# Hybrid convolution-attention layer with shared and routed mixture-of-experts feed-forward

A Trainium2 kernel in raw Bass, and a series of changes to it. Each change is traced through the code, then its result is given.

The kernel runs in two phases over eight tiles of 128 tokens. In the first phase PE projects each tile in five groups through two banks of `psP`, ACT copies the groups out, DVE forms a gated short convolution and the normalised queries and keys, and PE, ACT and DVE compute windowed attention in `psW`, the output projection and the router. SP moves the tiles, the shifted convolution rows in `u1` and `u2` and the weights, while Pool computes reciprocal square roots, stores rows and scatters routing slots into a DRAM `table`. In the second phase the shared expert loads rows and stores its results into the output, then the routed jobs gather rows and add theirs into the output or into `x1_dram`, which is added to the output last; both apply gate, up and down matrices. Each engine runs its own instruction stream, and counted semaphores, mostly a fixed number of increments per tile or job, order one engine after another.

## The inputs

The reference program's inputs, by name, type and shape:

~~~text
x: float32 [1, 1024, 1024]
mix_norm_w: float32 [1, 1024]
w_in: float32 [1, 1024, 2304]
conv_w: float32 [1, 3, 512]
q_norm_w: float32 [1, 64]
k_norm_w: float32 [1, 64]
sinks: float32 [1, 8]
conv_out_norm_w: float32 [1, 512]
attn_out_norm_w: float32 [1, 512]
w_out: float32 [1, 1024, 1024]
ffn_norm_w: float32 [1, 1024]
w_router: float32 [1, 1024, 64]
router_bias: float32 [1, 64]
w_exp_gate: float32 [1, 64, 1024, 256]
w_exp_up: float32 [1, 64, 1024, 256]
w_exp_down: float32 [1, 64, 256, 1024]
w_sh_gate: float32 [1, 1024, 256]
w_sh_up: float32 [1, 1024, 256]
w_sh_down: float32 [1, 256, 1024]
~~~

## The kernel

This version passes the check below. Parts that the changes do not touch are left out, as marked.

~~~python
from contextlib import ExitStack
import concourse.bass as bass
from concourse import mybir
F32 = mybir.dt.float32
BF16 = mybir.dt.bfloat16
I32 = mybir.dt.int32
ALU = mybir.AluOpType
ACT = mybir.ActivationFunctionType
AX = mybir.AxisListType
P = 128
EPS = 1e-6
BIG = 1e30
SCALE_ROUTED = 2.5
class Tile:
    def __init__(self, t):
        self.t, self.par, self.buf, self.use = t, t % 2, (t + 1) % 3, t // 3 + 1
        self.rows = slice(t * P, (t + 1) * P)
def hymba_moe(nc, x, mix_norm_w, w_in, conv_w, q_norm_w, k_norm_w, sinks, conv_out_norm_w, attn_out_norm_w,
              w_out, ffn_norm_w, w_router, router_bias, w_exp_gate, w_exp_up, w_exp_down, w_sh_gate, w_sh_up,
              w_sh_down, out):
    S, D = x.shape[1], x.shape[2]
    DC = conv_w.shape[2]
    HD = q_norm_w.shape[1]
    NH = sinks.shape[1]
    DA = NH * HD
    DIN = w_in.shape[2]
    DKV = (DIN - 3 * DC - DA) // 2
    NKV = DKV // HD
    HP = NH // NKV
    NE = w_router.shape[2]
    FE = w_exp_gate.shape[3]
    NG, TOPG, TOPK = 8, 4, 8
    EG = NE // NG
    NT = S // P
    KT = D // P
    FT = FE // P
    assert NT == 8 and KT == 8 and NKV == 2 and DC == DA == 512 and FT == 2
    HB = P // 2
    JMAX = S * TOPK // P + NE // 2
    JT = JMAX + 6
    MIN_JOBS = S * TOPK // P
    NSLOT = 4
    NSH = NT
    SLOTW = 3 * KT * FE
    x2, out2 = x[0], out[0]
    mixw_d, convw_d = mix_norm_w[0], conv_w[0]
    with ExitStack() as ctx:
        def sb(name, shape, dt=F32):
            return ctx.enter_context(nc.sbuf_tensor(name, shape, dt))
        def sem(name):
            return ctx.enter_context(nc.semaphore(name))
        xn_dram = nc.dram_tensor("xn_dram", [S, D], F32).ap()
        x1_dram = nc.dram_tensor("x1_dram", [S, D], F32).ap()
        table = nc.dram_tensor("slot_table", [NE * S, 2], F32).ap()
        psP = ctx.enter_context(nc.psum_tensor("psP", [P, 2, 512], F32))
        psT = ctx.enter_context(nc.psum_tensor("psT", [P, 8, 128], F32))
        psW = ctx.enter_context(nc.psum_tensor("psW", [P, 4, 512], F32))
        WIN = KT * DIN
        wts = sb("wts", [P, WIN + KT * D])
        w_in_sb = wts[:, 0:WIN].rearrange("p (k n) -> p k n", k=KT)
        w_out_sb = wts[:, WIN:WIN + KT * D].rearrange("p (k n) -> p k n", k=KT)
        assert WIN == 3 * SLOTW and KT * D >= SLOTW
        ident = sb("ident", [P, P])
        minus_half = sb("minus_half", [P, 16])
        ones_bf = sb("ones_bf", [P, P], BF16)
        tri_bf = sb("tri_bf", [P, P], BF16)
        upper_bf = sb("upper_bf", [NE, 2 * NE], BF16)
        gtri = sb("gtri", [P, NG, NG])
        bias = sb("bias", [P, NH, 2 * P])
        iota_j = sb("iota_j", [NE, 2 * JT])
        mixw = sb("mixw", [P, KT])
        outw = sb("outw", [P, KT])
        qw = sb("qw", [P, 1])
        kw = sb("kw", [P, 1])
        sink = sb("sink", [P, NH])
        convw = sb("convw", [P, 3, DC])
        ffnw = sb("ffnw", [P, D])
        rbias = sb("rbias", [P, NE])
        wr = sb("wr", [P, KT, NE])
        zrow = sb("zrow", [2, DC])
        one_col = sb("one_col", [P, 1])
        AREA = 14 * 1024
        area = sb("area", [P, AREA])
        at = [0]
        def cut(words):
            at[0] += words
            assert at[0] <= AREA
            return area[:, at[0] - words:at[0]]
# ... lines 89 to 93 left out
        yT = xnT = cut(D).rearrange("p (k n) -> p k n", k=KT)
        ys = cut(DC + DA)
        y_conv, y_attn = ys[:, 0:DC], ys[:, DC:DC + DA]
        c_sb, h_sb, b_sb, q_sb = cut(DC), cut(DC), cut(DC), cut(DA)
        u1, u2 = cut(DC), cut(DC)
        setup = pT.rearrange("p h k -> p (h k)")
        dist_i = setup[:, 0:2 * P].bitcast(I32)
# ... lines 101 to 105 left out
        kv_sb = sb("kv_sb", [P, 2, 2 * DKV])
        u_sb = c_sb
        kn = sb("kn", [P, DKV])
        qT = sb("qT", [P, HP, P])
        kT = sb("kT", [P, 2, P])
# ... lines 111 to 152 left out
        GUW = KT * FE
# ... lines 154 to 179 left out
        s_wout_ld = sem("wout_ld")
        s_init_st = sem("init_st")
        s_u_st = sem("u_st")
        s_u_ld = sem("u_ld")
        s_xn_st = sem("xn_st")
        x1_st = [sem(f"x1_st{b}") for b in range(2)]
# ... lines 186 to 188 left out
        s_txn = sem("txn")
        s_tqk = sem("tqk")
        s_ty = sem("ty")
        s_scores = sem("scores")
# ... lines 193 to 249 left out
        r_ld = [sem(f"r_ld{b}") for b in range(2)]
        sh_st = [sem(f"sh_st{b}") for b in range(2)]
        win_ld = [sem(f"win_ld_{g}") for g in ("c", "h", "b", "q", "kv")]
        gu_ld = [sem(f"gu_ld{b}") for b in range(NSLOT)]
# ... lines 254 to 256 left out
        N_CONST = 11
        GROUPS = [("c", DC, DC), ("h", 2 * DC, DC), ("b", 0, DC), ("q", 3 * DC, DA), ("kv", 3 * DC + DA, 2 * DKV)]
        NGR = len(GROUPS)
        N_RT = NG + 17
        N_SL = 5
        CD = 13
        J_TAB = 3
        tiles = [Tile(t) for t in range(NT)]
        def front(step):
            for T in tiles:
                N = tiles[T.t + 1] if T.t + 1 < NT else None
                NN = tiles[T.t + 2] if T.t + 2 < NT else None
                step(T, N, NN, tiles[T.t - 1] if T.t else None)
# ... lines 270 to 284 left out
        def carry(eng):
            eng.sem_inc(carried[eng.engine], 1)
        def bc(ap, shape):
            return ap.to_broadcast(shape)
        block = ctx.enter_context(nc.Block())
        @block.sync
        def _(sp):
            def load_x(T):
                sp.dma_start(x_sb[:, T.buf], x2[T.rows, :]).then_inc(x_ld[T.buf], 16)
            load_x(tiles[0])
            for g, (_, c0, n) in enumerate(GROUPS):
                sp.dma_start(w_in_sb[:, :, c0:c0 + n], w_in[0].rearrange("(k p) n -> p k n", p=P)[:, :, c0:c0 + n]) \
                  .then_inc(win_ld[g], 16)
                if g == 2:
                    sp.wait_ge(s_const_pool, 15)
            load_x(tiles[1])
            sp.dma_start(w_out_sb, w_out[0].rearrange("(k p) n -> p k n", p=P)).then_inc(s_wout_ld, 16)
            load_x(tiles[2])
            sp.wait_ge(s_const_dve, 5)
            sp.dma_start(table.rearrange("(p q j) c -> p q (j c)", p=P, q=NE * S // (P * P)),
                         bc(tabT[:, 0:P, :].rearrange("p j c -> p (j c)").unsqueeze(1), [P, NE * S // (P * P), 2 * P])) \
              .then_inc(s_init_st, 16)
            def shift_u(T):
                sp.wait_ge(s_u_ready, T.t + 1)
                if T.t:
                    sp.wait_ge(s_conv, T.t * 6)
                    sp.wait_ge(s_u_st, T.t * 16)
                sp.dma_start(u1[1:P, :], u_sb[0:P - 1, :]).then_inc(s_u_ld, 16)
                sp.dma_start(u2[2:P, :], u_sb[0:P - 2, :]).then_inc(s_u_ld, 16)
                sp.dma_start(u1[0:1, :], zrow[1:2, :]).then_inc(s_u_ld, 16)
                sp.dma_start(u2[0:2, :], zrow[:, :]).then_inc(s_u_ld, 16)
                sp.wait_ge(s_u_ld, (T.t + 1) * 64)
                if T.t + 1 < NT:
                    sp.dma_start(zrow[:, :], u_sb[P - 2:P, :]).then_inc(s_u_st, 16)
            shift_u(tiles[0])
            def step(T, N, NN, B):
                if B and NN:
                    sp.wait_ge(x1_st[B.par], (B.t // 2 + 1) * 16)
                    sp.wait_ge(s_xn_ready, T.t * 3)
                    load_x(NN)
                if N:
                    shift_u(N)
            front(step)
            def load_gu(slot, gate, up):
                w = wts[:, slot * SLOTW:slot * SLOTW + 2 * GUW]
                sp.dma_start(w[:, 0:GUW], gate.rearrange("(p k) f -> p (k f)", k=KT)).then_inc(gu_ld[slot], 16)
                sp.dma_start(w[:, GUW:2 * GUW], up.rearrange("(p k) f -> p (k f)", k=KT)).then_inc(gu_ld[slot], 16)
            def load_dn(slot, down):
                w = wts[:, slot * SLOTW + 2 * GUW:(slot + 1) * SLOTW]
                sp.dma_start(w, down.rearrange("(p k) f -> p (k f)", k=FT)).then_inc(dn_ld[slot], 16)
            def load_w(slot, gate, up, down):
                load_gu(slot, gate, up)
                load_dn(slot, down)
            sp.wait_ge(s_proj, NT * NGR)
            load_w(0, w_sh_gate[0], w_sh_up[0], w_sh_down[0])
            load_w(1, w_exp_gate[0, 0], w_exp_up[0, 0], w_exp_down[0, 0])
            load_w(2, w_exp_gate[0, 1], w_exp_up[0, 1], w_exp_down[0, 1])
            def shared_rows(j, par):
                sp.dma_start(xg[:, par], xn_dram[bass.ds(j * P, P), :]).then_inc(r_ld[par], 16)
# ... lines 344 to 352 left out
            def shared_out(j, par):
                sp.wait_ge(s_y_ready, j + 1)
                sp.dma_start(out2[bass.ds(j * P, P), :], ysb[:, par]).then_inc(sh_st[par], 16)
            for j in range(NSH):
                if j + 2 < NSH:
# ... lines 358 to 361 left out
            def expert(w, e):
                return w[0, bass.ds(e, 1)].rearrange("a k f -> (a k) f")
# ... lines 364 to 382 left out
        def _(pool):
            def const(dst, src):
                pool.dma_start(dst, src, allow_slow_non_contiguous=True).then_inc(s_const_ld, 16)
            pool.dma_start(mixw[:, :], mix_norm_w[0].rearrange("(k p) -> p k", p=P),
                           allow_slow_non_contiguous=True).then_inc(s_mixw_ld, 16)
            nc.gpsimd.memset(minus_half[:, :], -0.5).then_inc(s_const_pool, 1)
            nc.gpsimd.memset(ident[:, :], 0.0).then_inc(s_const_pool, 1)
            pool.wait_ge(s_const_pool, 2)
            nc.gpsimd.affine_select(out=ident[:, :], in_=ident[:, :], compare_op=ALU.not_equal, fill=1.0, base=0,
                                    pattern=[[-1, P]], channel_multiplier=1).then_inc(s_const_pool, 1)
            def rsqrt(out_, in_, n, sem_, before):
                pool.wait_ge(sem_, before)
                nc.gpsimd.tensor_tensor(out_, in_, minus_half[:, 0:n], ALU.pow).then_inc(sem_, 1)
            def rsqrt_x(T):
                rsqrt(st_x[:, 2:3], st_x[:, 1:2], 1, s_x_rms, T.t * 2 + 1)
# ... lines 398 to 422 left out
            nc.gpsimd.iota(dist_i, pattern=[[-P, 2], [-1, P]], base=P, channel_multiplier=1) \
                .then_inc(s_const_pool, 1)
            nc.gpsimd.iota(iota_ji, pattern=[[1, 2], [2, JT]], base=0, channel_multiplier=0).then_inc(s_const_pool, 1)
            nc.gpsimd.iota(eo_i, pattern=[[S, NE]], base=0, channel_multiplier=0).then_inc(s_const_pool, 1)
            nc.gpsimd.iota(tok_i[:, :, :], pattern=[[P, NT], [0, 8]], base=0, channel_multiplier=1) \
                .then_inc(s_const_pool, 1)
            def store(T):
                pool.wait_ge(s_xn_ready, (T.t + 1) * 3)
                pool.dma_start(xn_dram[T.rows, :], xn).then_inc(s_xn_st, 16)
                pool.dma_start(x1_dram[T.rows, :], x_sb[:, T.buf]).then_inc(x1_st[T.par], 16)
            def rsqrt_qk(T):
                rsqrt(st_q[:, 2, :], st_q[:, 1, :], NH + NKV, s_qk_norm, T.t * 8 + 5)
            def rsqrt_yc(T):
                rsqrt(st_y[:, 2, 0:1], st_y[:, 1, 0:1], 1, s_yc_rms, T.t * 2 + 1)
            def rsqrt_ya(T):
                rsqrt(st_y[:, 2, 1:2], st_y[:, 1, 1:2], 1, s_ya_rms, T.t * 2 + 1)
            def rsqrt_xn(T):
                rsqrt(st_n[:, 2:3], st_n[:, 1:2], 1, s_xn_ready, T.t * 3 + 1)
            def scatter_slots(t):
                if t == 0:
                    pool.wait_ge(s_init_st, 16)
                if t + 3 < NT:
                    pool.wait_ge(s_u_ld, 64 * (t + 4))
                pool.wait_ge(s_slots, N_SL * (t + 1))
                for j in range(8):
                    n = t * 8 + j
                    pool.indirect_dma_start(out=table[:, :],
                                            out_offset=bass.IndirectOffsetOnAxis(ap=slot_i[:, n:n + 1], axis=0),
                                            in_=pay[:, t, j, :], in_offset=None).then_inc(s_sc_tab, 16)
            rsqrt_qk(tiles[0])
            rsqrt_x(tiles[1])
            rsqrt_yc(tiles[0])
            def step(T, N, NN, B):
                if B:
                    rsqrt_xn(B)
                    store(B)
                if T.t >= 2:
                    scatter_slots(T.t - 2)
                rsqrt_ya(T)
                if N:
                    rsqrt_qk(N)
                if NN:
                    rsqrt_x(NN)
                if N:
                    rsqrt_yc(N)
# ... lines 468 to 473 left out
            pool.wait_ge(s_jobrow, 4)
            for b in range(2):
                pool.indirect_dma_start(out=tabT[0:JMAX, b * HB:(b + 1) * HB, :].rearrange("p j c -> p (j c)"),
                                        out_offset=None, in_=table.rearrange("(r j) c -> r (j c)", j=HB),
                                        in_offset=bass.IndirectOffsetOnAxis(ap=jobrow_i[:, b:b + 1], axis=0),
                                        bounds_check=NE * S // HB - 1, oob_is_err=False).then_inc(s_jobs_ld, 16)
            def gather(j, par, copies):
                pool.wait_ge(s_xg_t, j - 1)
                nc.gpsimd.tensor_copy(gidx[:, par:par + 1], tab_i[:, bass.ds(j - NSH, 1)]).then_inc(s_idx_cp, 1)
                pool.wait_ge(s_idx_cp, copies + 1)
                carry(pool)
                pool.indirect_dma_start(out=xg[:, par], out_offset=None, in_=xn_dram[:, :],
                                        in_offset=bass.IndirectOffsetOnAxis(ap=gidx[:, par:par + 1], axis=0),
                                        bounds_check=S - 1, oob_is_err=False).then_inc(g_ld[par], 16)
            def scatter(j, par, copies):
                nc.gpsimd.tensor_copy(sidx[0][:, par:par + 1], tab_i[0:HB, bass.ds(j - NSH, 1)]).then_inc(s_idx_cp, 1)
                nc.gpsimd.tensor_copy(sidx[1][:, par:par + 1], tabB_i[:, bass.ds(j - NSH, 1)]).then_inc(s_idx_cp, 1)
                pool.wait_ge(s_idx_cp, copies + 2)
                pool.wait_ge(s_y_ready, j + 1)
                for b in range(2):
                    pool.wait_ge(sh_st[b], 8 * NSH)
                for b in range(2):
                    r = slice(b * HB, (b + 1) * HB)
                    pool.wait_ge(s_added[b], (j - NSH) * 16)
                    carry(pool)
                    pool.indirect_dma_start(out=(out2, x1_dram)[b][:, :],
                                            out_offset=bass.IndirectOffsetOnAxis(ap=sidx[b][:, par:par + 1], axis=0),
                                            in_=ysb[r, par], in_offset=None, bounds_check=S - 1,
                                            oob_is_err=False, compute_op=ALU.add).then_inc(s_added[b], 16)
            pool.wait_ge(s_tab, 3)
            gather(NSH, 0, 0)
            gather(NSH + 1, 1, 1)
            gather(NSH + 2, 0, 2)
            gather(NSH + 3, 1, 3)
            pool.wait_ge(x1_st[0], 8 * NT)
            pool.wait_ge(x1_st[1], 8 * NT)
            pool.wait_ge(s_n_jobs, 4)
            n = pool.value_load(n_jobs[0:1, 0:1], min_val=MIN_JOBS, max_val=JMAX)
            def jobs(i, ks):
                for k in ks:
                    j = i * 2 + (NSH + k)
                    gather(j + 4, k, i * 6 + (4 + 3 * k))
                    scatter(j, k, i * 6 + (5 + 3 * k))
            routed_jobs(pool, 0, jobs)
            pool.wait_ge(g_ld[0], ((n + 5) // 2) * 16)
            pool.wait_ge(g_ld[1], ((n + 4) // 2) * 16)
            for b in range(2):
                pool.wait_ge(s_added[b], n * 16)
            carry(pool)
            rows = 2 * P
            for a in range(S // rows):
                pool.dma_start(out2[a * rows:(a + 1) * rows, :].rearrange("(p r) n -> p (r n)", r=2),
                               x1_dram[a * rows:(a + 1) * rows, :].rearrange("(p r) n -> p (r n)", r=2),
                               accum_op=ALU.add, max_dma_last_dim=8192).then_inc(s_merged, 16)
            pool.wait_ge(s_merged, 16 * S // rows)
        @block.tensor
        def _(pe):
            def mm(out_, lhsT, rhs, start, stop):
                return nc.tensor.matmul(out_, lhsT, rhs, start=start, stop=stop)
            def t_x(T):
                pe.wait_ge(x_ld[T.buf], T.use * 16)
                if T.t == 1:
                    pe.wait_ge(s_uT_ready, 1)
                for k in range(KT):
                    i = nc.tensor.transpose(psT[:, k, :], x_sb[:, T.buf, k * P:(k + 1) * P], ident[:, :])
                i.then_inc(s_tx, 1)
            def project(T, g, ks=range(KT)):
                _, c0, n = GROUPS[g]
                bank = (NGR * T.t + g) % 2
                if 0 in ks:
                    if g == 0:
                        pe.wait_ge(s_uT_ready, T.t + 1)
                    if T.t or g >= 2:
                        pe.wait_ge(s_proj_out, T.t * NGR + (g - 1))
                for k in ks:
                    i = mm(psP[:, bank, 0:n], uT[:, k, :], w_in_sb[:, k, c0:c0 + n], k == 0, k == KT - 1)
                if KT - 1 in ks:
                    i.then_inc(s_proj, 1)
            def t_qk(T):
                pe.wait_ge(s_qk_norm, (T.t + 1) * 8)
                for hp in range(HP):
                    nc.tensor.transpose(psW[:, 0, hp * P:(hp + 1) * P], qn[:, hp * P:(hp + 1) * P], ident[:, :])
                nc.tensor.transpose(psP[:, (NGR * T.t + 4) % 2, 2 * P:3 * P], kn[:, :], ident[:, :]).then_inc(s_tqk, 1)
            def scores(T):
                pe.wait_ge(s_qkT, (T.t + 1) * 2)
                if T.t:
                    pe.wait_ge(s_x1_ready, T.t)
                if T.t >= 2:
                    pe.wait_ge(s_pos_ready, T.t - 1)
                for hp in range(HP):
                    for half in range(0 if T.t else 1, 2):
                        for kv in range(NKV):
                            r = slice(kv * HD, (kv + 1) * HD)
                            h = kv * HP + hp
                            o = psW[:, h // 2, ((h % 2) * 2 + half) * P:((h % 2) * 2 + half + 1) * P]
                            i = mm(o, qT[r, hp, :], kT[r, T.par if half else 1 - T.par, :], True, True)
                i.then_inc(s_scores, 1)
            def t_p(T, first):
                pe.wait_ge(s_exps, (T.t + 1) * 9)
                for h in range(NH):
                    for half in range(1 if first else 0, 2):
                        n = h * 2 + half
                        i = nc.tensor.transpose(psW[:, n // 4, (n % 4) * P:(n % 4 + 1) * P],
                                                s_sb[:, h, half * P:(half + 1) * P], ident[:, :])
                i.then_inc(s_pt, 1)
            def p_v(T, first):
# ... lines 580 to 587 left out
            def t_y(T):
# ... lines 589 to 594 left out
                for k in range(KT):
                    i = nc.tensor.transpose(psT[:, k, :], ys[:, k * P:(k + 1) * P], ident[:, :])
                i.then_inc(s_ty, 1)
            def out_project(T, n):
# ... lines 599 to 604 left out
            def t_xn(T):
                pe.wait_ge(s_xn_ready, (T.t + 1) * 3)
                for k in range(KT):
                    i = nc.tensor.transpose(psT[:, k, :], xn[:, k * P:(k + 1) * P], ident[:, :])
                i.then_inc(s_txn, 1)
            def router(T):
                pe.wait_ge(s_xnT_ready, T.t + 1)
                for k in range(KT):
                    i = mm(psW[:, 1, 0:NE], xnT[:, k, :], wr[:, k, :], k == 0, k == KT - 1)
                i.then_inc(s_logits, 1)
            def position(T):
                pe.wait_ge(s_route, (T.t + 1) * N_RT)
                mm(psW[:, 1, 0:NE], ones_bf[:, :], msum[:, T.t, :], True, False)
                mm(psW[:, 1, 0:NE], tri_bf[:, :], m_all[:, T.t, :], False, False)
                mm(psW[:, 1, 0:NE], ones_bf[:, :], eo_bf[:, :], False, True).then_inc(s_position, 1)
            def step(T, N, NN, B):
                first = B is None
                if N:
                    project(N, 0, range(0, 6 if first else KT))
                if first:
                    t_qk(T)
                    project(N, 0, range(6, KT))
                    pe.wait_ge(s_qkT, 2)
                    project(N, 1)
                scores(T)
                if first:
                    project(N, 2)
                    project(N, 3, range(0, 3))
                elif N:
                    project(N, 1)
                if B:
                    t_xn(B)
                if B and N:
                    project(N, 2)
                t_p(T, first)
                if B and N:
                    project(N, 3, range(0, 3))
                if first:
                    project(N, 3, range(3, 5))
                p_v(T, first)
                if B:
                    router(B)
                if N:
                    project(N, 3, range(5 if first else 3, KT))
                    project(N, 4, range(0, 4))
                t_y(T)
                if N:
                    project(N, 4, range(4, KT))
                if first:
                    pe.wait_ge(s_wout_ld, 16)
                out_project(T, 0)
                if N:
                    t_qk(N)
                if B:
                    position(B)
                if NN:
                    t_x(NN)
                out_project(T, 1)
            def t_job(j, par, loads, nth):
# ... lines 664 to 666 left out
                for k in range(KT):
                    i = nc.tensor.transpose(psT[:, k, :], xg[:, par, k * P:(k + 1) * P], ident[:, :])
                i.then_inc(s_xg_t, 1)
            def gate_up(j, par, ks=range(KT)):
# ... lines 671 to 675 left out
                for k in ks:
                    i = mm(psP[:, par, :].rearrange("p (m f) -> p m f", m=2), xT[par][:, k, :], w[:, :, k, :], k == 0,
                           k == KT - 1)
                if KT - 1 in ks:
                    i.then_inc(s_gu, 1)
            def gate_up_halves(j, par, w0):
# ... lines 682 to 685 left out
                for k in range(KT):
                    mm(psP[0:HB, par, :].rearrange("p (m f) -> p m f", m=2), xT[par][:, k, 0:HB], w[:, :, k, :], k == 0,
                       k == KT - 1)
                    i = mm(psP[HB:P, par, :].rearrange("p (m f) -> p m f", m=2), xT[par][:, k, HB:P], gu_b[par][:, :, k, :],
                           k == 0, k == KT - 1)
                i.then_inc(s_gu, 1)
            def t_h(j):
                pe.wait_ge(s_h_ready, j + 1)
                for f in range(FT):
                    i = nc.tensor.transpose(psW[:, 0, f * P:(f + 1) * P], hh[:, f * P:(f + 1) * P], ident[:, :])
                i.then_inc(s_th, 1)
            def down(j):
# ... lines 698 to 718 left out
            t_x(tiles[0])
            for g in range(NGR):
                pe.wait_ge(win_ld[g], 16)
                project(tiles[0], g)
# ... lines 723 to 725 left out
            TL = tiles[-1]
# ... lines 727 to 729 left out
            t_job(0, 0, r_ld, 1)
            pe.wait_ge(s_proj_out, NT * NGR)
            pe.wait_ge(gu_ld[0], 32)
            gate_up(0, 0)
# ... lines 734 to 751 left out
            for j in range(1, NSH):
# ... lines 753 to 762 left out
                if j == J_TAB:
# ... lines 764 to 766 left out
                    for n, (j0, c) in enumerate(((0, 0), (0, 1), (HB, 0))):
                        i = nc.tensor.transpose(psW[:, 1, n * P:(n + 1) * P], tabT[:, j0:j0 + P, c], ident[:, :])
                    i.then_inc(s_tab_t, 1)
                t_h(j)
            pe.wait_ge(s_n_jobs, 4)
            n = pe.value_load(n_jobs[0:1, 0:1], min_val=MIN_JOBS, max_val=JMAX)
            def jobs(i, ks):
                for k in ks:
                    r = i * 2 + k
                    was = pe.value_load(ring_i[0:1, bass.ds(r, 1)], min_val=0, max_val=NE)
                    now = pe.value_load(ring_i[0:1, bass.ds(r + 1, 1)], min_val=1, max_val=NE)
                    gate_up_halves(r + NSH, k, (now % NSLOT) * SLOTW)
                    down_halves(r + NSH - 1, (was % NSLOT) * SLOTW)
                    t_job(r + NSH + 2, k, g_ld, i + 2)
                    t_h(r + NSH)
# ... lines 782 to 785 left out
        def _(act):
            A = nc.scalar.activation
            def x_square(T):
                act.wait_ge(x_ld[T.buf], T.use * 16)
                A(junk[:, :], x_sb[:, T.buf], ACT.Square, accum_out=st_x[:, 0:1]).then_inc(s_x_sq, 1)
            def read_group(T, g):
                name, _, n = GROUPS[g]
                bank = (NGR * T.t + g) % 2
                dst = {"c": c_sb, "h": h_sb, "b": b_sb, "q": q_sb}.get(name)
                if name == "kv":
# ... lines 796 to 798 left out
                if T.t:
                    if name == "c":
                        act.wait_ge(s_conv, T.t * 6)
                        act.wait_ge(s_u_st, T.t * 16)
                    if name == "h":
                        act.wait_ge(s_u_ready, T.t)
# ... lines 805 to 808 left out
                    if name == "kv":
                        act.wait_ge(s_pv, T.t)
                act.wait_ge(s_proj, T.t * NGR + g + 1)
                A(dst, psP[:, bank, 0:n], ACT.Copy, scale=st_x[:, 2:3]).then_inc(s_proj_out, 1)
            def read_qk(T):
                act.wait_ge(s_tqk, T.t + 1)
                if T.t:
                    act.wait_ge(s_scores, T.t)
                A(qT.rearrange("p h n -> p (h n)"), psW[:, 0, :], ACT.Copy, scale=qw[:, 0:1]).then_inc(s_qkT, 1)
                A(kT[:, T.par, :], psP[:, (NGR * T.t + 4) % 2, 2 * P:3 * P], ACT.Copy, scale=kw[:, 0:1]).then_inc(s_qkT, 1)
            def exps(T, first):
                a = P if first else 0
                act.wait_ge(s_soft, (T.t + 1) * 5)
                for h in range(NH):
                    A(s_sb[:, h, a:2 * P], s_sb[:, h, a:2 * P], ACT.Exp, bias=st_s[:, 2, h:h + 1],
                      accum_out=st_s[:, 4, h:h + 1]).then_inc(s_exps, 1)
                A(st_s[:, 5, :], st_s[:, 3, :], ACT.Exp).then_inc(s_exps, 1)
            def read_p(T, first):
                act.wait_ge(s_pt, T.t + 1)
                if first:
                    act.wait_ge(s_init_st, 16)
                    act.wait_ge(s_const_dve, CD + 3 + NH)
                    A(pT[:, :, :].rearrange("p (h a) k -> p h a k", a=2)[:, :, 1, :],
                      psW[:, :, :].rearrange("p b (a c k) -> p (b a) c k", a=2, c=2)[:, :, 1, :], ACT.Copy) \
                        .then_inc(s_pT_ready, 1)
                else:
                    act.wait_ge(s_pv, T.t)
                    A(pT.rearrange("p h k -> p (h k)"), psW[:, :, :].rearrange("p b n -> p (b n)"), ACT.Copy) \
                        .then_inc(s_pT_ready, 1)
            def y_conv_square(T):
                act.wait_ge(s_conv, (T.t + 1) * 6)
                A(junk[:, 0:DC], y_conv, ACT.Square, accum_out=st_y[:, 0, 0:1]).then_inc(s_yc_sq, 1)
            def y_conv_scale(T):
                act.wait_ge(s_yc_rms, (T.t + 1) * 2)
                A(y_conv, y_conv, ACT.Copy, scale=st_y[:, 2, 0:1]).then_inc(s_yc_scaled, 1)
            def y_attn_square(T):
                act.wait_ge(s_o_norm, (T.t + 1) * 3)
                A(junk[:, DC:2 * DC], y_attn, ACT.Square, accum_out=st_y[:, 0, 1:2]).then_inc(s_ya_sq, 1)
            def y_attn_scale(T):
                act.wait_ge(s_ya_rms, (T.t + 1) * 2)
                A(y_attn, y_attn, ACT.Copy, scale=st_y[:, 2, 1:2]).then_inc(s_ya_scaled, 1)
            def x1_square(T):
                act.wait_ge(s_x1_ready, T.t + 1)
                A(junk[:, :], x_sb[:, T.buf], ACT.Square, accum_out=st_n[:, 0:1]).then_inc(s_x1_sq, 1)
            def read_xn(T):
                act.wait_ge(s_txn, T.t + 1)
                act.wait_ge(s_outproj, T.t + 1)
                A(xnT, psT[:, :, :], ACT.Copy).then_inc(s_xnT_ready, 1)
            def sigmoid(T):
                act.wait_ge(s_logits, T.t + 1)
                act.wait_ge(s_yT_ready, T.t + 1)
                A(sc[:, :], psW[:, 1, 0:NE], ACT.Sigmoid).then_inc(s_sigm, 1)
            def step(T, N, NN, B):
                first = B is None
                if B:
                    x1_square(B)
                if N:
                    read_group(N, 0)
                if first:
                    y_conv_square(T)
                    y_conv_scale(T)
                    read_group(N, 1)
                exps(T, first)
                if B and N:
                    read_group(N, 1)
                if B:
                    read_xn(B)
                if N:
                    read_group(N, 2)
                read_p(T, first)
                y_attn_square(T)
                if B:
                    sigmoid(B)
                y_attn_scale(T)
                if N:
                    read_group(N, 3)
                    read_group(N, 4)
                if NN:
                    x_square(NN)
                if N:
                    read_qk(N)
                    y_conv_square(N)
                    y_conv_scale(N)
            x_square(tiles[0])
            for g in range(NGR):
                read_group(tiles[0], g)
            x_square(tiles[1])
# ... lines 896 to 898 left out
            TL = tiles[-1]
# ... lines 900 to 902 left out
            def silu(j, par):
                act.wait_ge(s_gu, j + 1)
                if not (isinstance(j, int) and j == 0):
                    act.wait_ge(s_h_ready, j)
                A(sg, psP[:, par, 0:FE], ACT.Silu).then_inc(s_silu, 1)
            def read_h(j):
                act.wait_ge(s_th, j + 1)
                if not (isinstance(j, int) and j == 0):
                    act.wait_ge(s_down, j)
                A(hT.rearrange("p f n -> p (f n)"), psW[:, 0, 0:FE], ACT.Copy).then_inc(s_hT_ready, 1)
            def read_y(j, par, static):
                act.wait_ge(s_down, j + 1)
                if static:
                    act.wait_ge(sh_st[0], 8 * NSH)
                    act.wait_ge(sh_st[1], 8 * NSH)
                else:
                    act.wait_ge(s_added[0], (j - (NSH + 1)) * 16)
# ... lines 920 to 931 left out
            def jobs(i, ks):
                for k in ks:
                    j = i * 2 + (NSH + 2 + k)
                    silu(j, k)
                    read_y(j - 1, 1 - k, False)
                    read_h(j)
# ... lines 938 to 943 left out
        def _(dve):
            V = nc.vector
            def mean_eps(tmp, src, n, sem_):
                V.tensor_scalar(tmp, src, 1.0 / n, EPS, ALU.mult, ALU.add).then_inc(sem_, 1)
            def constants():
                dve.wait_ge(s_const_pool, 15)
                V.memset(one_col[:, :], 1.0).then_inc(s_const_dve, 1)
                V.memset(zrow[:, :], 0.0).then_inc(s_const_dve, 1)
                V.memset(msum[:, 0, :], 0.0).then_inc(s_const_dve, 1)
                V.memset(tabT[:, :, 0], float(S)).then_inc(s_const_dve, 1)
# ... lines 954 to 967 left out
                V.tensor_tensor(far, far, far_b, ALU.add).then_inc(s_const_dve, 1)
                dve.wait_ge(s_const_dve, CD + 3)
                for h in range(NH):
                    V.scalar_tensor_tensor(out=bias[:, h, :], in0=dist, scalar=-(2.0 ** (-8.0 * (h + 1) / NH)),
                                           in1=far, op0=ALU.mult, op1=ALU.add).then_inc(s_const_dve, 1)
                dve.wait_ge(s_const_dve, CD + 3 + NH)
                dve.wait_ge(s_const_ld, 16 * N_CONST)
            def x_rms(T):
                dve.wait_ge(s_x_sq, T.t + 1)
                mean_eps(st_x[:, 1:2], st_x[:, 0:1], D, s_x_rms)
            def read_uT(T):
                dve.wait_ge(s_tx, T.t + 1)
                if T.t:
                    dve.wait_ge(s_proj, T.t * NGR)
                V.tensor_tensor(uT, psT[:, :, :], bc(mixw[:, :].unsqueeze(2), [P, KT, P]), ALU.mult) \
                 .then_inc(s_uT_ready, 1)
            def u_mul(T):
                dve.wait_ge(s_proj_out, T.t * NGR + 2)
                V.tensor_tensor(u_sb, c_sb, h_sb, ALU.mult).then_inc(s_u_ready, 1)
            def conv(T):
                dve.wait_ge(s_u_ld, (T.t + 1) * 64)
                dve.wait_ge(s_u_ready, T.t + 1)
                b = T.t * 6
                V.tensor_tensor(u2, u2, convw[:, 0, :], ALU.mult).then_inc(s_conv, 1)
                V.tensor_tensor(u1, u1, convw[:, 1, :], ALU.mult).then_inc(s_conv, 1)
                dve.wait_ge(s_conv, b + 2)
                V.tensor_tensor(u2, u2, u1, ALU.add).then_inc(s_conv, 1)
                dve.wait_ge(s_conv, b + 3)
                V.tensor_tensor(u1, u_sb, convw[:, 2, :], ALU.mult).then_inc(s_conv, 1)
                dve.wait_ge(s_conv, b + 4)
                V.tensor_tensor(u2, u2, u1, ALU.add).then_inc(s_conv, 1)
            def conv_gate(T):
                dve.wait_ge(s_conv, T.t * 6 + 5)
                dve.wait_ge(s_proj_out, T.t * NGR + 3)
                if T.t:
                    dve.wait_ge(s_ty, T.t)
                V.tensor_tensor(y_conv, u2, b_sb, ALU.mult).then_inc(s_conv, 1)
            def y_conv_rms(T):
                dve.wait_ge(s_yc_sq, T.t + 1)
                mean_eps(st_y[:, 1, 0:1], st_y[:, 0, 0:1], DC, s_yc_rms)
            def qk_norm(T):
                k = kv_sb[:, T.par, 0:DKV]
                b = T.t * 8
                dve.wait_ge(s_proj_out, T.t * NGR + NGR)
                if T.t:
                    dve.wait_ge(s_tqk, T.t)
                V.tensor_tensor(dsq[:, :], q_sb, q_sb, ALU.mult).then_inc(s_qk_norm, 1)
                dve.wait_ge(s_qk_norm, b + 1)
# ... lines 1016 to 1025 left out
                V.tensor_tensor(qn.rearrange("p (h v d) -> p v h d", h=HP, v=NKV),
                                q_sb.rearrange("p (v h d) -> p v h d", h=HP, v=NKV),
                                bc(st_q[:, 2, 0:NH].rearrange("p (v h) -> p v h", v=NKV).unsqueeze(3),
                                   [P, NKV, HP, HD]), ALU.mult).then_inc(s_qk_norm, 1)
                V.tensor_tensor(kn[:, :].rearrange("p (h d) -> p h d", h=NKV), k.rearrange("p (h d) -> p h d", h=NKV),
                                bc(st_q[:, 2, NH:NH + NKV].unsqueeze(2), [P, NKV, HD]), ALU.mult) \
                 .then_inc(s_qk_norm, 1)
# ... lines 1033 to 1064 left out
            def y_attn_rms(T):
                dve.wait_ge(s_ya_sq, T.t + 1)
                mean_eps(st_y[:, 1, 1:2], st_y[:, 0, 1:2], DA, s_ya_rms)
# ... lines 1068 to 1073 left out
            def x1_add(T):
                dve.wait_ge(s_outproj, T.t + 1)
                V.tensor_tensor(x_sb[:, T.buf], psW[:, 2:4, :].rearrange("p a n -> p (a n)"), x_sb[:, T.buf], ALU.add) \
                 .then_inc(s_x1_ready, 1)
# ... lines 1078 to 1091 left out
                def done(i, wait=True):
                    i.then_inc(s_route, 1)
                    n[0] += 1
                    if wait:
                        dve.wait_ge(s_route, b + n[0])
# ... lines 1097 to 1126 left out
            def read_pos(T):
                dve.wait_ge(s_position, T.t + 1)
                V.scalar_tensor_tensor(out=addr[:, :], in0=psW[:, 1, 0:NE], scalar=1.0,
                                       in1=m_all[:, T.t, :], op0=ALU.add,
                                       op1=ALU.mult).then_inc(s_pos_ready, 1)
# ... lines 1132 to 1146 left out
            def step(T, N, NN, B):
                first = B is None
                if B:
                    x1_add(B)
                    xn_make(B)
                soft_a(T, first)
                soft_b(T, first)
                if N:
                    u_mul(N)
                    conv(N)
                o_norm(T)
                y_attn_rms(T)
                if B:
                    route(B)
                read_yT(T)
                if N:
                    qk_norm(N)
                if NN:
                    x_rms(NN)
                if B:
                    read_pos(B)
                if NN:
                    read_uT(NN)
                if N:
                    conv_gate(N)
                if B:
                    slots(B)
                if N:
                    y_conv_rms(N)
# ... lines 1176 to 1186 left out
            def read_xT(j, par):
                dve.wait_ge(s_xg_t, j + 1)
                if not (isinstance(j, int) and j < 2):
                    dve.wait_ge(s_gu, j - 1)
                V.tensor_copy(xT[par], psT[:, :, :]).then_inc(s_xT_ready, 1)
            def h_mul(j, par, w):
# ... lines 1193 to 1195 left out
                V.scalar_tensor_tensor(out=hh.rearrange("t (f p) -> t p f", f=FT),
                                       in0=sg.rearrange("t (p f) -> t p f", f=FT), scalar=w,
                                       in1=psP[:, par, FE:2 * FE].rearrange("t (p f) -> t p f", f=FT),
                                       op0=ALU.mult, op1=ALU.mult).then_inc(s_h_ready, 1)
            front(step)
            TL = tiles[-1]
# ... lines 1202 to 1257 left out
            def read_tab():
                dve.wait_ge(s_tab_t, 1)
                V.tensor_copy(tab_i, psW[:, 1, 0:JT]).then_inc(s_tab, 1)
                V.tensor_copy(tab_w, psW[:, 1, P:P + JT]).then_inc(s_tab, 1)
                V.tensor_copy(tabB_i, psW[0:HB, 1, 2 * P:2 * P + JT]).then_inc(s_tab, 1)
            def read_shared(j, par):
                dve.wait_ge(s_down, j + 1)
                if j >= 2:
                    dve.wait_ge(sh_st[par], 16 * (j // 2))
                V.tensor_copy(ysb[:, par], psW[:, 2:4, :].rearrange("p a n -> p (a n)")).then_inc(s_y_ready, 1)
            def loaded(ld, e, n):
                for sl in range(NSLOT):
                    loads = (e + (NSLOT - sl)) // NSLOT
                    dve.wait_ge(ld[sl], (loads + (1 >> loads)) * n)
# ... lines 1272 to 1307 left out
            def jobs(i, ks):
                for k in ks:
                    r = i * 2 + (2 + k)
                    h_mul(r + NSH, k, tab_w[:, bass.ds(r, 1)])
                    read_xT(r + (NSH + 2), k)
                    copy_dn(r)
                    copy_gu(r + 2, k)
            routed_jobs(dve, 1, jobs)
_INS = ["x", "mix_norm_w", "w_in", "conv_w", "q_norm_w", "k_norm_w", "sinks", "conv_out_norm_w", "attn_out_norm_w",
        "w_out", "ffn_norm_w", "w_router", "router_bias", "w_exp_gate", "w_exp_up", "w_exp_down", "w_sh_gate",
        "w_sh_up", "w_sh_down"]
def kernel(**inputs):
# ... lines 1320 to 1325 left out
    for name in _INS:
        a = _np.ascontiguousarray(inputs[name])
        arrays[f"in_{name}_dram"] = a
        args.append(nc.dram_tensor(f"in_{name}_dram", a.shape, _mybir.dt.from_np(a.dtype), kind="ExternalInput").ap())
    shape = inputs["x"].shape
    args.append(nc.dram_tensor("out_0_dram", shape, _mybir.dt.from_np(_np.dtype("float32")),
                               kind="ExternalOutput").ap())
    hymba_moe(nc, *args)
    r = _run(nc, [arrays], core_ids=[0])
    return r.results[0]["out_0_dram"]
~~~

## The check

Each version is built for the chip and then run in the instruction-level simulator with its race detector on. The run must end, and the outputs must be finite and agree with the reference within bounds. A version can fail by a data race (a PSUM bank conflict among them), a semaphore race, a deadlock, NaN or inf, wrong values, a read of memory that it has not written, or a refusal by the build. The simulator fills memory that was never written with NaN and refuses most reads of bytes that still belong to an earlier tile.

## Change 1, to the kernel above

~~~diff
--- before.py
+++ after.py
@@ -985,7 +985,7 @@
                 dve.wait_ge(s_proj_out, T.t * NGR + 2)
                 V.tensor_tensor(u_sb, c_sb, h_sb, ALU.mult).then_inc(s_u_ready, 1)
             def conv(T):
-                dve.wait_ge(s_u_ld, (T.t + 1) * 64)
+                dve.wait_ge(s_u_ld, (T.t + 1) * 32)
                 dve.wait_ge(s_u_ready, T.t + 1)
                 b = T.t * 6
                 V.tensor_tensor(u2, u2, convw[:, 0, :], ALU.mult).then_inc(s_conv, 1)
~~~

The change lowers the count that `conv` waits for on `s_u_ld` from 64 to 32 per tile, and `shift_u` is left as it was. Two things are to be checked: whether every DMA that `shift_u` issues into `u1` and `u2` has landed when `conv` first multiplies them, and whether the new count for a later tile can be reached only by that tile's own loads.

`shift_u` issues four DMAs per tile on SP, into `u1[1:P, :]`, `u2[2:P, :]`, `u1[0:1, :]` and `u2[0:2, :]`, each with `.then_inc(s_u_ld, 16)`. No wait stands between them, so all four can be in flight together, and they total 64. For the first tile `conv` on DVE passes at 32 and multiplies all 128 rows of `u2` and `u1`.

The Trainium skill, page "DMA: Bandwidth & Descriptors", states that completion is not FIFO per issuing engine and that a partial count on a shared semaphore does not tell which bytes have landed. Any of the four can supply the 32, so rows of `u1` or `u2` can still be in flight when they are multiplied. `s_u_ready` orders only `u_sb`.

For `T.t` = 1 the count is 64, which the first tile's four loads reach alone, so the second `conv` need not wait for its own loads. That is a second fault. The first tile's wait stands earlier on DVE's queue, so the ambiguous 32 is met first.

Verdict: it fails with a semaphore race.

Result: the version failed with a semaphore race.

~~~text
SemaphoreRace: DVE (I-4672) waits for semaphore $107 u_ld >= 32, which can be met by SP (I-65) (incremented it to 16), SP (I-66) (incremented it to 32) and also by SP (I-67) (incremented it to 48), SP (I-68) (incremented it to 64): on hardware the wait may pass after either.
~~~

## Change 2, to the kernel above

~~~diff
--- before.py
+++ after.py
@@ -49,6 +49,7 @@
             return ctx.enter_context(nc.sbuf_tensor(name, shape, dt))
         def sem(name):
             return ctx.enter_context(nc.semaphore(name))
+        u_dram = nc.dram_tensor("u_dram", [S + 2, DC], F32).ap()
         xn_dram = nc.dram_tensor("xn_dram", [S, D], F32).ap()
         x1_dram = nc.dram_tensor("x1_dram", [S, D], F32).ap()
         table = nc.dram_tensor("slot_table", [NE * S, 2], F32).ap()
@@ -304,18 +305,16 @@
             sp.dma_start(table.rearrange("(p q j) c -> p q (j c)", p=P, q=NE * S // (P * P)),
                          bc(tabT[:, 0:P, :].rearrange("p j c -> p (j c)").unsqueeze(1), [P, NE * S // (P * P), 2 * P])) \
               .then_inc(s_init_st, 16)
+            sp.dma_start(u_dram[0:2, :], zrow[:, :]).then_inc(s_init_st, 16)
+            sp.wait_ge(s_init_st, 32)
             def shift_u(T):
                 sp.wait_ge(s_u_ready, T.t + 1)
+                sp.dma_start(u_dram[T.t * P + 2:(T.t + 1) * P + 2, :], u_sb).then_inc(s_u_st, 16)
+                sp.wait_ge(s_u_st, (T.t + 1) * 16)
                 if T.t:
                     sp.wait_ge(s_conv, T.t * 6)
-                    sp.wait_ge(s_u_st, T.t * 16)
-                sp.dma_start(u1[1:P, :], u_sb[0:P - 1, :]).then_inc(s_u_ld, 16)
-                sp.dma_start(u2[2:P, :], u_sb[0:P - 2, :]).then_inc(s_u_ld, 16)
-                sp.dma_start(u1[0:1, :], zrow[1:2, :]).then_inc(s_u_ld, 16)
-                sp.dma_start(u2[0:2, :], zrow[:, :]).then_inc(s_u_ld, 16)
-                sp.wait_ge(s_u_ld, (T.t + 1) * 64)
-                if T.t + 1 < NT:
-                    sp.dma_start(zrow[:, :], u_sb[P - 2:P, :]).then_inc(s_u_st, 16)
+                sp.dma_start(u1, u_dram[T.t * P + 1:(T.t + 1) * P + 1, :]).then_inc(s_u_ld, 16)
+                sp.dma_start(u2, u_dram[T.t * P:(T.t + 1) * P, :]).then_inc(s_u_ld, 16)
             shift_u(tiles[0])
             def step(T, N, NN, B):
                 if B and NN:
@@ -440,9 +439,7 @@
                 rsqrt(st_n[:, 2:3], st_n[:, 1:2], 1, s_xn_ready, T.t * 3 + 1)
             def scatter_slots(t):
                 if t == 0:
-                    pool.wait_ge(s_init_st, 16)
-                if t + 3 < NT:
-                    pool.wait_ge(s_u_ld, 64 * (t + 4))
+                    pool.wait_ge(s_init_st, 32)
                 pool.wait_ge(s_slots, N_SL * (t + 1))
                 for j in range(8):
                     n = t * 8 + j
@@ -491,8 +488,6 @@
                 pool.wait_ge(s_idx_cp, copies + 2)
                 pool.wait_ge(s_y_ready, j + 1)
                 for b in range(2):
-                    pool.wait_ge(sh_st[b], 8 * NSH)
-                for b in range(2):
                     r = slice(b * HB, (b + 1) * HB)
                     pool.wait_ge(s_added[b], (j - NSH) * 16)
                     carry(pool)
@@ -507,6 +502,8 @@
             gather(NSH + 3, 1, 3)
             pool.wait_ge(x1_st[0], 8 * NT)
             pool.wait_ge(x1_st[1], 8 * NT)
+            for b in range(2):
+                pool.wait_ge(sh_st[b], 8 * NSH)
             pool.wait_ge(s_n_jobs, 4)
             n = pool.value_load(n_jobs[0:1, 0:1], min_val=MIN_JOBS, max_val=JMAX)
             def jobs(i, ks):
@@ -985,7 +982,7 @@
                 dve.wait_ge(s_proj_out, T.t * NGR + 2)
                 V.tensor_tensor(u_sb, c_sb, h_sb, ALU.mult).then_inc(s_u_ready, 1)
             def conv(T):
-                dve.wait_ge(s_u_ld, (T.t + 1) * 64)
+                dve.wait_ge(s_u_ld, (T.t + 1) * 32)
                 dve.wait_ge(s_u_ready, T.t + 1)
                 b = T.t * 6
                 V.tensor_tensor(u2, u2, convw[:, 0, :], ALU.mult).then_inc(s_conv, 1)
~~~

The change routes the shifted rows through `u_dram`, adds a second increment of `s_init_st`, drops the `s_u_ld` wait in `scatter_slots` and hoists the `sh_st` waits. Two things are to be checked: whether all rows of `u_dram` that `u1` and `u2` load have landed before each load, and whether the table fill is complete when `read_p` writes `pT` after waiting for 16.

Rows 0 and 1 of `u_dram` come from `zrow`; tile t stores rows 128t + 2 to 128t + 129. It loads rows 128t + 1 to 128t + 128 into `u1` and 128t to 128t + 127 into `u2`. SP passes `sp.wait_ge(s_init_st, 32)` before any shift, and `sp.wait_ge(s_u_st, (T.t + 1) * 16)` before each pair of loads. With one store per tile, every row needed has landed, the previous tile's last two included. `s_conv` at 6t frees `u1` and `u2`; `conv` of tile t - 1 had waited for 32t, so the next 32 belong to tile t.

The fill and the zero-row store post 16 each, so 16 alone names neither. On the first tile, however, ACT runs `y_conv_square` before `read_p`, and that waits for `s_conv` at 6. This count follows the loads, which SP issued after 32. The fill is complete.

The scatters wait for 32 too, and they write `table`, which the loads counted by the dropped `s_u_ld` wait do not touch. `sh_st` totals 4 × 16 = 64 = `8 * NSH` per parity, and Pool waits for it ahead of `jobs`, where `scatter` is called.

Verdict: it passes the check.

Result: the version passed the check.

## Change 3, to the kernel above

~~~diff
--- before.py
+++ after.py
@@ -314,8 +314,7 @@
                 sp.dma_start(u1[0:1, :], zrow[1:2, :]).then_inc(s_u_ld, 16)
                 sp.dma_start(u2[0:2, :], zrow[:, :]).then_inc(s_u_ld, 16)
                 sp.wait_ge(s_u_ld, (T.t + 1) * 64)
-                if T.t + 1 < NT:
-                    sp.dma_start(zrow[:, :], u_sb[P - 2:P, :]).then_inc(s_u_st, 16)
+                sp.dma_start(zrow[:, :], u_sb[P - 2:P, :]).then_inc(s_u_st, 16)
             shift_u(tiles[0])
             def step(T, N, NN, B):
                 if B and NN:
~~~

The change makes `shift_u` copy the last two rows of `u_sb` into `zrow` after every tile, the last tile included. Two things are to be checked: whether the four loads that read `zrow` have finished before each copy overwrites it, and whether the last tile's read of `u_sb` is complete before any later phase writes those bytes of `area`.

Two of the four loads read `zrow`: those into `u1[0:1, :]` and `u2[0:2, :]`. All four post 16 to `s_u_ld`, and SP passes `sp.wait_ge(s_u_ld, (T.t + 1) * 64)` before it issues the copy into `zrow`. That is the full total, so each copy overwrites `zrow` only after its readers are done.

The copy now runs for eight tiles and brings `s_u_st` to 8 × 16 = 128. The waits on it are `sp.wait_ge(s_u_st, T.t * 16)` in `shift_u` and `act.wait_ge(s_u_st, T.t * 16)` in `read_group`. With `T.t` at most 7, both stop at 112. No engine waits for 128, so the end of the program is not ordered after the eighth copy's increment of `s_u_st`.

No later load reads `zrow`, so the output values are not at stake. The program can end with an increment of `s_u_st` that no engine has been ordered after.

Verdict: it fails with a semaphore race.

Result: the version failed with a semaphore race.

~~~text
SemaphoreRace: The program ends on core 0 but no engine of the core is ordered after these semaphore increments. Wait for each on core 0 before the program ends (a plain Pool drain also waits for Pool's own DMAs):
  semaphore $106 u_st: SP (I-148) (incremented it to 128)
~~~

## Change 4, on top of change 2

~~~diff
--- before.py
+++ after.py
@@ -440,6 +440,8 @@
             def scatter_slots(t):
                 if t == 0:
                     pool.wait_ge(s_init_st, 32)
+                if t + 3 < NT:
+                    pool.wait_ge(s_u_ld, 32 * (t + 4))
                 pool.wait_ge(s_slots, N_SL * (t + 1))
                 for j in range(8):
                     n = t * 8 + j
@@ -487,6 +489,8 @@
                 nc.gpsimd.tensor_copy(sidx[1][:, par:par + 1], tabB_i[:, bass.ds(j - NSH, 1)]).then_inc(s_idx_cp, 1)
                 pool.wait_ge(s_idx_cp, copies + 2)
                 pool.wait_ge(s_y_ready, j + 1)
+                for b in range(2):
+                    pool.wait_ge(sh_st[b], 8 * NSH)
                 for b in range(2):
                     r = slice(b * HB, (b + 1) * HB)
                     pool.wait_ge(s_added[b], (j - NSH) * 16)
@@ -823,7 +827,7 @@
             def read_p(T, first):
                 act.wait_ge(s_pt, T.t + 1)
                 if first:
-                    act.wait_ge(s_init_st, 16)
+                    act.wait_ge(s_init_st, 32)
                     act.wait_ge(s_const_dve, CD + 3 + NH)
                     A(pT[:, :, :].rearrange("p (h a) k -> p h a k", a=2)[:, :, 1, :],
                       psW[:, :, :].rearrange("p b (a c k) -> p (b a) c k", a=2, c=2)[:, :, 1, :], ACT.Copy) \
~~~

The change adds a wait on `s_u_ld` to `scatter_slots` and waits on `sh_st` to `scatter`, and raises the count on `s_init_st` in `read_p` to 32. Two things are to be checked: whether `s_u_ld` can reach `32 * (t + 4)` without any Pool work queued behind that wait, and whether the DMAs on `s_init_st` total 32 before `read_p` needs them.

Pool reaches `scatter_slots` for tile t in step t + 2 and waits for 32(t + 4), the loads of tiles 0 to t + 3. At t = 4 that is 256, the total of eight tiles. SP issues tile t + 3's loads in its own step t + 2, for t up to 3 after `x1_st` and `s_xn_ready` for tile t + 1; Pool's `rsqrt_xn(B)` and `store(B)` for that tile stand before the scatter. The loads also need `conv_gate` of tile t + 2, from DVE's step t + 1, and `u_mul(N)`. DVE runs it before `y_attn_rms`, `qk_norm(N)`, `x_rms(NN)` and `y_conv_rms(N)`, and ACT reads groups 0 and 1 before `y_attn_scale`. So what Pool holds behind the wait, `rsqrt_ya`, `rsqrt_qk`, `rsqrt_x` and `rsqrt_yc`, is not needed. `rsqrt_x` for tile t + 3 ran in step t + 1.

SP posts 16 to `s_init_st` from the table fill and 16 from the zero-row store, 32 in all. Both need only the constants, and SP itself waits for 32 before the first shift.

The added waits ask `sh_st` for 64, which Pool has already passed ahead of `jobs`.

Verdict: it passes the check.

Result: the version passed the check.
